# A change to a kernel

A Trainium2 kernel in raw Bass. Each change is traced through the code before it is run; then its result is given, and at the end why.

## The inputs

From the reference program:

~~~python
D_MODEL = 1024
BATCH = 1
SEQ = 512
DEPTH = 2
CHUNK = 64
MEM_LEN = 256
EPS = 1e-6
NEG_INF = -1e30
A_Q_HEADS = 8
A_KV_HEADS = 2
A_HEAD_DIM = 64
A_WINDOW = 128
A_WIN_CHUNKS = A_WINDOW // CHUNK
A_WIDTH = A_Q_HEADS * A_HEAD_DIM
B_HEADS = 4
B_KEY_DIM = 128
B_VAL_DIM = 128
B_WIDTH = B_HEADS * B_VAL_DIM
ROT_BASE = 10000.0
C_WIDTH = D_MODEL
C_CONV = 3
X_HEADS = 4
X_HEAD_DIM = D_MODEL // X_HEADS
EVEN_SPLITS = (A_WIDTH,
               A_KV_HEADS * A_HEAD_DIM,
               A_KV_HEADS * A_HEAD_DIM,
               A_WIDTH,
               B_HEADS * B_KEY_DIM,
               B_HEADS * B_KEY_DIM,
               B_WIDTH,
               B_WIDTH)
EVEN_IN = sum(EVEN_SPLITS)
EVEN_SPLIT_POINTS = tuple(int(p) for p in np.cumsum(EVEN_SPLITS)[:-1])
MIX_WIDTH = A_WIDTH + B_WIDTH
ODD_IN = 4 * C_WIDTH
N_EVEN = (DEPTH + 1) // 2
N_ODD = DEPTH // 2
DEPTH_2 = 1
POOL_WINDOWS = (2, 4, 8, 16)
POOL_GROUPS = 4
POOL_GROUP_DIM = D_MODEL // 8
MLA_HEADS = 8
def setup_inputs(seed=0):
    out = dict(first_inputs(seed))
    for name, value in second_inputs(seed + 1).items():
        if name != "x":
            out[name + "_2"] = value
    return out
def setup_inputs(seed=0):
    import zlib
    import numpy as np
    out = dict(_drawn_inputs(seed))
    spreads = {}
    factors = {'e_norm': 3.01,
     'e_sink': 64.0,
     'o_norm': 2.917,
     'o_conv_b': 3.846,
     'c_norm': 8.0,
     'c_mem_norm': 8.0,
     'gate_b_2': 6.28,
     'q_norm_g_2': 5.214,
     'kv_norm_g_2': 5.827,
     'mem_norm_g_2': 8.0,
     'b_router_group_2': 64.0,
     'b_router_expert_2': 31.384,
     'pool_scale_2': 8.0,
     'ffn_norm_g_2': 4.813}
    for name, (base, spread) in spreads.items():
        noise = np.random.default_rng([zlib.crc32(name.encode()), seed]).standard_normal(out[name].shape)
        drawn = base * np.exp(spread * noise) if base else spread * noise
        out[name] = __import__('jax').numpy.asarray(drawn.astype(out[name].dtype))
    for name, factor in factors.items():
        out[name] = (out[name] * factor).astype(out[name].dtype)
    return out
~~~

## The kernel

This version passes the check below. Parts that the changes do not touch are left out, as marked.

~~~python
from contextlib import ExitStack
import numpy as np
import concourse.bass as bass
from concourse import mybir
F32 = mybir.dt.float32
F32R = mybir.dt.float32r
I32 = mybir.dt.int32
U32 = mybir.dt.uint32
ALU = mybir.AluOpType
ACT = mybir.ActivationFunctionType
AX = mybir.AxisListType
P = 128
T = 512
TT = T // P
D = 1024
KT = D // P
MEM = 256
MT = MEM // P
# ... lines 19 to 22 left out
BANKS = 4
# ... lines 24 to 58 left out
UNIT0, ACC0, RELEASE = {}, {}, []
_u = _a = _used = 0
for _name, _n, _accs, _ends in STREAM:
    UNIT0[_name], ACC0[_name] = _u, _a
    for _i in range(_n):
# ... lines 64 to 67 left out
        if _ends == "turned":
            RELEASE.append(("full", _a + (5, 6, 4)[_i]))
        elif _ends == "each" or _i == _n - 1:
            RELEASE.append(("full", _done))
# ... lines 72 to 91 left out
def build(nc, stream, x_in, mem_in, mem2_in, vectors, tables, decay, window, causal, pool_edge, positions, ident_in,
          router_w, router_b, iota_in, slot_in, before_in, w_gu, w_dn, out):
    ctx = ExitStack()
    with ctx:
        def sb(name, shape, dt=F32):
            return ctx.enter_context(nc.sbuf_tensor(name, shape, dt))
        def sem(name):
            return ctx.enter_context(nc.semaphore(name))
        X = sb("X", [P, KT, T])
        xa_hi = sb("xa_hi", [P, KT, T], F32R)
# ... lines 102 to 107 stand in the diff
        RB = sb("RB", [P, T])
        RBm = sb("RBm", [P, MEM])
        sq = sb("sq", [P, 2, T])
        ident = sb("ident", [P, P])
        ones = sb("ones", [P, P])
        vec = sb("vec", [P, N_VECTORS])
        root = sb("root", [P, 4])
        rc = sb("rc", [P, 4])
        rcm = sb("rcm", [P, 4])
# ... lines 117 to 125 left out
        snk = sb("snk", [P, 4, 2])
        esnk = sb("esnk", [P, 4, 2])
        rcp = sb("rcp", [P, 4, 2])
        sb("line_b", [P, 2 * HALF_LINE])
        before_experts = ExitStack()
        def early(name, shape, dt=F32):
            return before_experts.enter_context(nc.sbuf_tensor(name, shape, dt))
# ... lines 133 to 138 stand in the diff
        ex_rings = sb("ex_rings", [P, 3 * RING * D])
        ex_low = sb("ex_low", [P, KT * T])
        ex_raw = sb("ex_raw", [P, TT, D])
        def ps(name, shape):
            return ctx.enter_context(nc.psum_tensor(name, shape, F32))
        G = ps("G", [P, BANKS, T])
        S = ps("S", [P, 2, T])
        TR = ps("TR", [P, T])
# ... lines 147 to 149 left out
        def A(lo, *shape):
            n = int(np.prod(shape))
            v = arena[:, lo:lo + n]
            if len(shape) == 2:
                v = v.rearrange("p (a b) -> p a b", a=shape[0])
            return v
        mem_hi = cm_hi[:, 0:KT * MEM].rearrange("p (a b) -> p a b", a=KT)
        mem_lo = cm_lo[:, 0:KT * MEM].rearrange("p (a b) -> p a b", a=KT)
        lat_hi = cm_hi[:, :].rearrange("p (a b) -> p a b", a=5)
        lat_lo = cm_lo[:, :].rearrange("p (a b) -> p a b", a=5)
# ... lines 160 to 163 left out
        full = sem("acc_full")
        evac = sem("acc_evacuated")
# ... lines 166 to 176 left out
        y_high = sem("y_high")
        y_low = sem("y_low")
        s_full = sem("score_full")
        s_max = sem("score_max")
        s_exp = sem("score_exp")
        s_norm = sem("score_norm")
        t_full = sem("prob_t")
# ... lines 184 to 189 stand in the diff
        av_t = sem("first_values_t")
        av_up = sem("first_values_ready")
        rsq = sem("ret_square")
        rsum = sem("ret_sum")
        rroot = sem("ret_root")
        gated = sem("ret_gated")
        vec_land = sem("vectors_landed")
# ... lines 197 to 263 left out
        for name, n, w, split, kind in NORMS:
# ... lines 265 to 269 left out
            if kind:
                cols += kind != "wide"
                bcs += kind != "cols only"
                diags += kind == "cols"
                roots += 1
                before_it = (bc_full, bcs) if kind == "wide" else (col_full, cols)
# ... lines 276 to 297 left out
        av = arena[:, 0:1024].rearrange("p (t h d) -> p t h d", t=TT, h=2)
        rot4 = A(6144, 4, T)
        bv = A(4096, 4, T)
        swaP, swaPT = A(6144, 2, T), A(7168, 2, T)
        decayT = A(1024, 4, T)
        retSD = A(6144, 4, T)
        ret_root, ret_rinv = [A(3072, T), sq[:, 1, :]], A(3584, T)
# ... lines 305 to 312 stand in the diff
        krope = A(1024, 2, T)
        cos2, sin2 = A(2048, T), A(2560, T)
        cosq, sinq = A(3072, T), A(3584, T)
        rope_pos, rope_cos, rope_sin, rope_ang, rope_turns = A(9216, T), A(9216, T), A(9728, T), A(10240, T), A(10752, T)
        kr_part = A(9216, 2, T)
        maskc = A(4096, P)
        RBf = A(4224, T)
        sumsq_f = U[:, 7, :]
# ... lines 321 to 323 left out
        qn, kn = U[:, 0:4, :], U[:, 4:8, :]
# ... lines 325 to 331 left out
        m2raw, q2 = A(2816, KT, MEM), A(3072, 4, T)
        k2t, v2t = A(5120, 4, MEM), A(6144, 2, T)
# ... lines 334 to 343 left out
        dn_w = [[[A(8192 + j * D, D) for j in range(2)], [ex_rings[:, 4096 + j * D:4096 + (j + 1) * D] for j in range(2)]],
                [[ex_rings[:, 6144 + j * D:6144 + (j + 1) * D] for j in range(2)],
                 [ex_rings[:, 8192:8192 + D], sq[:, :, :].rearrange("p a b -> p (a b)")]]]
# ... lines 347 to 349 left out
        before = A(10624, P)
# ... lines 351 to 378 left out
        def score(u, lo, hi):
            if u < SU["x0"]:
                first = ACC0["e_ag"] + u // TT
            else:
                first = 3 if u >= SU["x2"] else 1 if u >= SU["mla"] else 0
            return S[:, at(u), lo:hi] if at(u) < 2 else G[:, (first + at(u)) % BANKS, lo:hi]
# ... lines 385 to 390 left out
        def x_o(j):
            return (O[:, :], G[:, 0, :], G[:, 1, :], O[:, :], TR[:, :], G[:, 0, :], G[:, 1, :], O[:, :])[j]
# ... lines 393 to 400 left out
        def _(sp):
# ... lines 402 to 409 left out
            sp.dma_start(RBm[:, :], window).then_inc(boot, 16)
# ... lines 411 to 424 left out
            sp.wait_ge(full, ACC0["w_out"] + KT)
# ... lines 426 to 448 left out
            def stores(again):
                for f in range(KT):
                    sp.wait_ge(fin, again * KT + f + 1)
                    sp.dma_start(out[:, f, :], U[:, f, :]).then_inc(stored, 16)
# ... lines 453 to 465 left out
        def _(pool):
            nc.gpsimd.memset(ones[:, :], 1.0).then_inc(consts, 1)
            nc.gpsimd.memset(eps[:, :], EPS).then_inc(consts, 1)
            def lows(first, last):
                with pool.Fori(first // RING, last // RING) as r:
                    for s in range(RING):
                        pool.wait_ge(high, r * RING + (s + 1))
                        nc.gpsimd.tensor_tensor(lo_ring[:, s, :], w_ring[:, s, :], hi_ring[:, s, :],
                                                ALU.subtract).then_inc(low, 1)
# ... lines 475 to 489 left out
        def _(act):
            act.wait_ge(consts, 2)
            state = {"high": 0}
            def highs_through(n):
                while state["high"] <= min(n, LOADED_PADDED - 1):
                    m = state["high"]
                    act.wait_ge(landed[m % RING], 16 * (m // RING + 1))
                    if m >= RING:
                        kind, value = RELEASE[m - RING]
                        act.wait_ge(full if kind == "full" else used, value)
                    nc.scalar.activation(hi_ring[:, m % RING, :], w_ring[:, m % RING, :], ACT.Copy).then_inc(high, 1)
                    state["high"] += 1
            def unit_done(name, i):
                highs_through(UNIT0[name] + i + RING)
            def norm_tile(name, f, src, gain, dst, ready):
# ... lines 505 to 512 left out
                if split:
                    nc.scalar.activation(dst, src, ACT.Identity, scale=gain).then_inc(xhi, 1)
            def norm_root(name, width):
                w = NB[name][3]
                act.wait_ge(col_full, COL[name] + 1)
                nc.scalar.activation(root[:, 0:w // P], O[:, 0:w // P], ACT.Sqrt, bias=eps[:, :],
                                     scale=1.0 / width).then_inc(col_root, 1)
            def wide_root(name):
                act.wait_ge(bc_full, BC[name] + 1)
                nc.scalar.activation(RB[:, :], TR[:, :], ACT.Sqrt, bias=eps[:, :], scale=1.0 / D).then_inc(col_root, 1)
# ... lines 523 to 534 left out
            def copy_t(u, dst, width, shape=None):
                act.wait_ge(t_full, u + 1)
                src = TR[:, 0:width]
                if shape:
                    src = src.rearrange("p (a b) -> p a b", b=P)
                nc.scalar.activation(dst, src, ACT.Copy).then_inc(pt_ready, 1)
            def high_of(ready, src, dst):
                act.wait_ge(*ready)
                nc.scalar.activation(dst, src, ACT.Copy).then_inc(y_high, 1)
            def gate(acc, g, logits, result, func, bias=0.0):
                act.wait_ge(evac, acc + 1)
# ... lines 546 to 549 left out
            for f in range(KT):
                act.wait_ge(x_land[f], 16)
                nc.scalar.activation(xa_hi[:, f, :], X[:, f, :], ACT.Identity, scale=V("e_norm", f)).then_inc(xhi, 1)
# ... lines 553 to 586 left out
            def ret_finish(h):
                act.wait_ge(rsum, h + 1)
                nc.scalar.activation(ret_root[h % 2], ret_sums(h), ACT.Sqrt, bias=eps[:, :],
                                     scale=1.0 / P).then_inc(rroot, 1)
            def ret_high(h):
                high_of((y_ready, YB["ret"] + h + 1), e_y32[:, h % 2, :], yb_hi[:, 4 + h, :])
            for h in range(4):
                unit_done("e_bg", h)
# ... lines 595 to 603 left out
                act.wait_ge(o_full, 4 + h + 1)
# ... lines 605 to 610 left out
            def mem_norm(name, raw, landed_sem, gain, beside, first_at, later):
                for f in range(KT):
                    norm_tile(name, f, raw[:, f, :], V(gain, f), mem_hi[:, f, :], (landed_sem, 16))
                    if f == first_at:
                        unit_done(beside, 0)
                for i in range(2 + later):
                    unit_done(beside, i)
                if NB[name][2]:
                    norm_root(name, D)
                unit_done(beside, 2 + later)
                if NB[name][2]:
                    act.wait_ge(rb_ready, BC[name] + 1)
            def residual(stage, norm, gain, split=True):
                for f in range(KT):
                    unit_done(stage, f)
                    norm_tile(norm, f, X[:, f, :], V(gain, f) if gain else None, xa_hi[:, f, :],
                              (evac, ACC0[stage] + f + 1))
# ... lines 628 to 650 stand in the diff
            cross(0, "c0")
            act.dma_start(Umem, mem_in).then_inc(mem_land[1], 16)
            act.dma_start(rope_pos.bitcast(I32), positions).then_inc(pos_land, 16)
            residual("o0", "o", "o_norm")
            wide_root("o")
            for f in range(KT):
                for i in range(4):
                    unit_done("conv", 4 * f + i)
                gate(ACC0["conv"] + 4 * f + 3, GB["conv"] + f, c_gl, c_gs, ACT.Silu)
                high_of((y_ready, YB["conv"] + f + 1), c_y32[:, f % 2, :], yb_hi[:, f, :])
# ... lines 661 to 664 left out
            for i, (dst, arg) in enumerate(((cos2, rope_cos), (sin2, rope_sin))):
# ... lines 666 to 668 left out
            for f in range(KT):
                unit_done("o1", f)
                act.wait_ge(evac, ACC0["o1"] + f + 1)
                nc.scalar.activation(xa_hi[:, f, :], X[:, f, :], ACT.Identity,
                                     scale=fm_gain[:, f:f + 1]).then_inc(xhi, 1)
# ... lines 674 to 678 left out
                nc.scalar.activation(sq[:, 1, :], X[:, f, :], ACT.Square, scale=V("final1", f)).then_inc(xsq, 1)
            unit_done("kvd", 0)
            act.wait_ge(bc_full, BC["fm"] + 1)
            nc.scalar.activation(RBf, TR[:, :], ACT.Sqrt, bias=eps[:, :], scale=1.0 / D).then_inc(fm_root, 1)
            act.wait_ge(fm_mid, 1)
            nc.scalar.activation(RB[:, :], RB[:, :], ACT.Sqrt, bias=eps[:, :], scale=1.0 / D).then_inc(col_root, 1)
            unit_done("kvd", 1)
# ... lines 686 to 699 left out
            for half in range(2):
                unit_done(f"uq{half}", 0)
                def one(u):
                    exps(base + u, 1, P * (u % TT + 1), 192 ** -0.5, mP)
# ... lines 704 to 743 left out
            def branch(stage, g0, bias, last=False):
                for f in range(0, KT, 2):
# ... lines 746 to 748 left out
                    if last and f == KT - 2:
                        act.wait_ge(full, ACC0[stage] + 2 * f + 2)
# ... lines 751 to 761 left out
            for u in range(8):
                hp, t = divmod(u, TT)
# ... lines 764 to 780 left out
            def raw_rows(f):
                act.wait_ge(tr_full, f + 1)
                src = row_bank(f).rearrange("p (t n) -> p t n", t=TT)
                nc.scalar.activation(ex_raw[:, :, f * P:(f + 1) * P], src, ACT.Copy).then_inc(raw_up, 1)
            for f in range(KT):
                unit_done("w_out", f)
                norm_tile("ffn", f, X[:, f, :], None, None, (evac, ACC0["w_out"] + f + 1))
                if f == 5:
                    act.wait_ge(rk_land, 32)
                    for dst, src in ((before_r, before), (ones_r, ones[:, :])):
                        nc.scalar.activation(dst, src, ACT.Copy).then_inc(rk_tab, 1)
# ... lines 792 to 798 left out
            for t in range(TT):
                nc.scalar.activation(tok_hi[:, t, :], ex_raw[:, t, :], ACT.Copy, scale=rc[:, t:t + 1]).then_inc(tm_hi, 1)
            for t in range(TT):
                nc.scalar.activation(row32[t], ex_raw[:, t, :], ACT.Copy, scale=rc[:, t:t + 1]).then_inc(row_up, 1)
# ... lines 803 to 806 left out
            def gathered(it):
                for b in range(2):
                    act.wait_ge(ga_full, it * 4 + (b + 1))
                    nc.scalar.activation(xg[:, 2 * b:2 * b + 2, :], G[:, b, :].rearrange("p (a b) -> p a b", b=2 * P),
                                         ACT.Copy).then_inc(xg_a, 1)
            def quad(it, more=True):
# ... lines 813 to 815 left out
                def hidden_t(p):
                    act.wait_ge(ht_full, it * 2 + (p + 1))
                    nc.scalar.activation(hid_t[p], pair_bank[p][:, 0:2 * P], ACT.Copy).then_inc(ht_ready, 1)
                def result(c):
                    act.wait_ge(dn_full, it * 4 + (c + 1))
                    nc.scalar.activation(ys_hi[:, c, :], G[:, c, :], ACT.Copy,
                                         scale=wslot[:, c // 2:c // 2 + 1]).then_inc(ys_h, 1)
# ... lines 823 to 839 left out
            def final(again, added):
# ... lines 841 to 849 left out
                nc.scalar.activation(root[:, :], O[:, 0:4], ACT.Sqrt, bias=eps[:, :],
                                     scale=1.0 / D).then_inc(col_root, 1)
                for f in range(KT):
                    nc.scalar.activation(U[:, f, :], X[:, f, :], ACT.Identity, scale=V("final2", f)).then_inc(gained, 1)
# ... lines 854 to 864 left out
        def _(dve):
# ... lines 866 to 876 left out
            def norm_tile(name, f, src, gain, hi, lo):
                base, sbase, n, w, split = NB[name]
                if split:
                    dve.wait_ge(xhi, sbase + f + 1)
                    nc.vector.scalar_tensor_tensor(lo, src, gain, hi, ALU.mult, ALU.subtract).then_inc(xlo, 1)
# ... lines 882 to 902 left out
            def norm_bc(name, dst):
                i, w = BC[name], NB[name][3]
                dve.wait_ge(bc_full, i + 1)
                nc.vector.tensor_copy(dst[:, 0:w], TR[:, 0:w]).then_inc(rb_ready, 1)
                dve.wait_ge(rb_ready, i + 1)
            def wide_inverse(name):
                dve.wait_ge(col_root, ROOT[name] + 1)
                nc.vector.reciprocal(RB[:, :], RB[:, :]).then_inc(rb_ready, 1)
# ... lines 911 to 914 left out
            def take(a):
                dve.wait_ge(full, a + 1)
            def scaled(a, dst, by, w=T, done=1):
                take(a)
                nc.vector.tensor_tensor(dst, G[:, a % BANKS, 0:w], by, ALU.mult).then_inc(evac, done)
            def by_token(a, dst, col):
                take(a)
                nc.vector.tensor_scalar(dst, G[:, a % BANKS, 0:T], col, None, ALU.mult).then_inc(evac, 1)
            def rotate_pair(a, heads, cos, sin):
# ... lines 924 to 927 left out
                nc.vector.tensor_tensor(rot4[:, 3, :], pB, cos, ALU.mult).then_inc(evac, 2)
                settle()
                dve.wait_ge(evac, a + 2)
# ... lines 931 to 935 left out
            def rotated(a, cos, sin, part=sq):
# ... lines 937 to 944 left out
                ins.then_inc(evac, 1)
                settle()
                dve.wait_ge(evac, a + 1)
            def maxima(u, heads, width, scale, mask=None, mask_at=0):
# ... lines 949 to 952 left out
                else:
# ... lines 954 to 957 left out
                    part = score(u, mask_at, width)
# ... lines 959 to 962 left out
            def negative_maxima(u, width, scale, mask, sink):
                dve.wait_ge(s_full, u + 1)
                for h in range(2):
                    part = score(u, h * width, (h + 1) * width)
# ... lines 967 to 969 left out
                nc.vector.tensor_tensor(snk[:, at(u), 0:2], nb[:, at(u), 0:2], nsink[:, sink:sink + 2],
                                        ALU.subtract).then_inc(s_max, 1)
            def normalise(u, heads, width, probs, sink=False):
                dve.wait_ge(s_exp, u + 1)
                if sink:
                    do(nc.vector.tensor_tensor(den[:, at(u), 0:heads], den[:, at(u), 0:heads],
                                               esnk[:, at(u), 0:heads], ALU.add))
                do(nc.vector.reciprocal(rcp[:, at(u), 0:heads], den[:, at(u), 0:heads]))
                for h in range(heads):
                    part = prob(probs, u, h * width, (h + 1) * width)
                    ins = nc.vector.tensor_scalar(part, part, rcp[:, at(u), h:h + 1], None, ALU.mult)
                    if h < heads - 1:
                        note(ins)
                ins.then_inc(s_norm, 1)
            yl = {"high": 0, "low": 0}
            def low_of(src, hi, lo, signal):
                yl["high"] += 1
                dve.wait_ge(y_high, yl["high"])
                nc.vector.tensor_tensor(lo, src, hi, ALU.subtract).then_inc(signal, 1)
# ... lines 989 to 993 left out
            for f in range(KT):
                dve.wait_ge(xhi, f + 1)
                nc.vector.scalar_tensor_tensor(xa_lo[:, f, :], X[:, f, :], V("e_norm", f), xa_hi[:, f, :], ALU.mult,
                                               ALU.subtract).then_inc(xlo, 1)
# ... lines 998 to 1014 left out
            nc.vector.tensor_tensor(ak[64:P, 1, :], G[64:P, a % BANKS, :], RB[64:P, :], ALU.mult).then_inc(evac, 1)
# ... lines 1016 to 1036 left out
            def swa_y(j):
                g = GB["ag"] + j
                dve.wait_ge(gate_done, g + 1)
                dve.wait_ge(o_full, j + 1)
# ... lines 1041 to 1109 left out
            def residual(stage, norm, gain, beside=None, later=0):
                tiles = 0
                for f in range(KT):
                    if beside and f == 2 + later:
                        norm_cols(beside, rcm)
                    a = ACC0[stage] + f
                    take(a)
                    nc.vector.tensor_tensor(X[:, f, :], X[:, f, :], G[:, a % BANKS, :], ALU.add).then_inc(evac, 1)
                    if beside and f == 3 + later:
                        norm_bc(beside, RBm)
                    while tiles < (f if not beside or f >= 3 + later else 0) or f == KT - 1 and tiles < KT:
                        g = tiles
                        norm_tile(norm, g, X[:, g, :], V(gain, g) if gain else None, xa_hi[:, g, :], xa_lo[:, g, :])
# ... lines 1123 to 1126 left out
            def rotation_angles():
# ... lines 1128 to 1134 left out
                do(nc.vector.tensor_scalar(ang, ang, V("inv2", 0), None, ALU.mult))
                for dst, quarter in ((rope_cos, 0.25), (rope_sin, 0.0)):
                    do(nc.vector.tensor_scalar(turns, ang, 1.0 / two_pi, quarter, ALU.mult, ALU.add))
                    do(nc.vector.tensor_copy(turns_i, turns))
                    do(nc.vector.tensor_copy(turns, turns_i))
                    do(nc.vector.scalar_tensor_tensor(dst, turns, -c1, ang, ALU.mult, ALU.add))
                    do(nc.vector.scalar_tensor_tensor(dst, turns, -c2, dst, ALU.mult, ALU.add))
                    do(nc.vector.scalar_tensor_tensor(dst, turns, -c3, dst, ALU.mult, ALU.add))
# ... lines 1143 to 1169 stand in the diff
            cross(0, "c0")
            residual("o0", "o", "o_norm")
            wide_inverse("o")
            do(nc.vector.memset(c_z[:, 0:2], 0.0))
            for f in range(KT):
                a = ACC0["conv"] + 4 * f
                scaled(a, c_gb, RB[:, :])
                scaled(a + 1, c_gc, RB[:, :])
                scaled(a + 2, c_u, RB[:, :])
                dve.wait_ge(evac, a + 3)
# ... lines 1180 to 1185 left out
                scaled(a + 3, c_gl[:, g % 2, :], RB[:, :])
                dve.wait_ge(gate_done, g + 1)
                nc.vector.tensor_tensor(c_y32[:, f % 2, :], c_cv, c_gs[:, g % 2, :], ALU.mult).then_inc(y_ready, 1)
                low_of(c_y32[:, f % 2, :], yb_hi[:, f, :], yb_lo[:, f, :], y_low)
# ... lines 1190 to 1198 left out
            for f in range(KT):
                take(ACC0["o1"] + f)
                nc.vector.tensor_tensor(X[:, f, :], X[:, f, :], G[:, (ACC0["o1"] + f) % BANKS, :],
                                        ALU.add).then_inc(evac, 1)
                dve.wait_ge(xhi, split0 + f + 1)
                nc.vector.scalar_tensor_tensor(xa_lo[:, f, :], X[:, f, :], fm_gain[:, f:f + 1], xa_hi[:, f, :],
                                               ALU.mult, ALU.subtract).then_inc(xlo, 1)
# ... lines 1206 to 1217 left out
            nc.vector.tensor_tensor(RB[:, :], RB[:, :], RBf, ALU.mult).then_inc(fm_mid, 1)
            dve.wait_ge(col_root, ROOT["fm"] + 1)
            do(nc.vector.reciprocal(RB[:, :], RB[:, :]))
            nc.vector.tensor_tensor(RB[:, :], RB[:, :], RBf, ALU.mult).then_inc(rb_ready, 1)
# ... lines 1222 to 1251 left out
            def beside(n):
# ... lines 1253 to 1255 left out
                if n < TT:
                    nc.vector.tensor_scalar(vh1[:, :, n * P:(n + 1) * P], bank.rearrange("p (h d) -> p h d", h=4),
                                            rck[:, n:n + 1], None, ALU.mult).then_inc(evac, 1)
                else:
                    nc.vector.tensor_tensor(kn1[:, n - TT, :], bank, RBk, ALU.mult).then_inc(evac, 1)
            for half in range(2):
                if half:
                    dve.wait_ge(o_full, 24 + 4)
# ... lines 1264 to 1270 left out
                def top(u):
                    t = u % TT
                    maxima(base + u, 1, P * (t + 1), 192 ** -0.5, maskc, P * t)
# ... lines 1274 to 1295 left out
            for g in range(4):
# ... lines 1297 to 1303 left out
                dve.wait_ge(evac, a + 1)
# ... lines 1305 to 1314 left out
                nc.vector.tensor_tensor(y[:, 0:16], y[:, 0:16], pu[:, 16:32], ALU.subtract).then_inc(y_ready, 1)
                dve.wait_ge(y_ready, YB["pooled"] + g + 1)
            for f in range(KT):
# ... lines 1318 to 1324 left out
                nc.vector.tensor_tensor(U[:, f, :], G[:, (a + 1) % BANKS, :], b_gs[:, g % 2, :],
                                        ALU.mult).then_inc(evac, 1)
# ... lines 1327 to 1337 left out
            for g in range(4):
                a = ACC0["pool_w"] + g
                take(a)
                nc.vector.tensor_scalar(p_y32[:, g % 2, :], G[:, a % BANKS, :], V("pool_scale", g), None,
                                        ALU.mult).then_inc(evac, 1)
                low_of(p_y32[:, g % 2, :], yb_hi[:, 4 + g, :], yb_lo[:, 4 + g, :], y_low)
            def branch(stage, g0, last=False):
                for f in range(0, KT, 2):
# ... lines 1346 to 1351 left out
                    for e in range(2):
                        dve.wait_ge(gate_done, g0 + f + e + 1)
                        take(a + 2 + e)
                        nc.vector.tensor_tensor(b_tmp, G[:, (a + 2 + e) % BANKS, :], b_gs[:, (g0 + f + e) % 2, :],
                                                ALU.mult).then_inc(evac, 1)
                        dve.wait_ge(evac, a + 3 + e)
# ... lines 1358 to 1385 left out
            for f in range(KT):
                a = ACC0["w_out"] + f
                take(a)
                nc.vector.tensor_tensor(X[:, f, :], X[:, f, :], G[:, a % BANKS, :], ALU.add).then_inc(evac, 1)
                dve.wait_ge(evac, a + 1)
                nc.vector.tensor_scalar(U[:, f, :], X[:, f, :], V("ffn", f), None, ALU.mult).then_inc(rt_in, 1)
# ... lines 1392 to 1438 left out
            nc.vector.tensor_tensor(r_t[0][:, :, 0:GROUPS], lg, spread(r_s[0], GROUPS), ALU.subtract).then_inc(rt_d, 1)
            nc.vector.tensor_tensor(r_s[8].unsqueeze(2), r_top[:, :, 1:2], r_top[:, :, 0:1],
                                    ALU.subtract).then_inc(rt_d, 1)
            dve.wait_ge(m_ready, 1)
            def rows_low(t):
                dve.wait_ge(tm_hi, t + 1)
                nc.vector.scalar_tensor_tensor(tok_lo[:, t, :], ex_raw[:, t, :], rc[:, t:t + 1], tok_hi[:, t, :],
                                               ALU.mult, ALU.subtract).then_inc(tm_lo, 1)
# ... lines 1447 to 1486 left out
            nc.vector.tensor_tensor(slot_table[:, :, :, 2:5:2], by_pair, slot_table[:, :, :, 1:4:2],
                                    ALU.subtract).then_inc(tab_ready, 1)
# ... lines 1489 to 1493 left out
            def slot_tokens(it, src):
                dve.wait_ge(ix_full, it + 1)
                nc.vector.tensor_scalar(slot_token, src[:, :, 0], 1.0, 0.0, ALU.subtract, ALU.max).then_inc(ix_ready, 1)
# ... lines 1497 to 1522 left out
            def quad(it, r, before=True, more=True, squares=False, primed=False):
# ... lines 1524 to 1527 left out
                def results(p):
                    for c in range(2 * p, 2 * p + 2):
                        dve.wait_ge(ys_h, it * 4 + (c + 1))
                        nc.vector.scalar_tensor_tensor(ys_lo[:, c, :], G[:, c, :], wslot[:, p:p + 1],
                                                       ys_hi[:, c, :], ALU.mult, ALU.subtract).then_inc(ys_l, 1)
# ... lines 1533 to 1577 left out
            def final(again):
# ... lines 1579 to 1584 left out
                for f in range(KT):
                    dve.wait_ge(gained, again * KT + f + 1)
                    nc.vector.tensor_tensor(U[:, f, :], U[:, f, :], TR[:, :], ALU.mult).then_inc(fin, 1)
# ... lines 1588 to 1601 left out
        def _(pe):
            pe.wait_ge(consts, 2)
            def mm(*args, **kw):
                return nc.tensor.matmul(*args, **kw)
# ... lines 1606 to 1611 left out
            def bank_free(a):
                if a >= BANKS:
                    pe.wait_ge(evac, a - BANKS + 1)
            def unit_ready(n):
                pe.wait_ge(low, n + 1)
            def tile(name, i, hi, lo, w=T, acc=None, k0=0, k=KT, part=0, ready=None):
# ... lines 1618 to 1627 left out
                ins.then_inc(full, 1)
            def first_two(name, hi, lo, ready, cut, bank_ready=None, beside=None):
                for ks in (range(cut), range(cut, KT)):
                    for i in range(2):
# ... lines 1632 to 1643 left out
                        if ks[-1] == KT - 1:
                            ins.then_inc(full, 1)
            def piece(name, i, hi, lo, ks):
                n, a = UNIT0[name] + i, ACC0[name] + i
                if ks[0] == 0:
                    unit_ready(n)
                    bank_free(a)
                for kk in ks:
                    ins = three(G[:, a % BANKS, :], n, slice(kk * P, (kk + 1) * P), hi[:, kk, :], lo[:, kk, :],
                                kk == 0, kk == KT - 1)
                if ks[-1] == KT - 1:
                    ins.then_inc(full, 1)
            def wide(name, units, tiles, hi, lo, k0=0, k=KT, beside=None):
                a = ACC0[name]
                per = k // units
                for i in range(units):
                    n = UNIT0[name] + i
                    unit_ready(n)
                    for t in range(tiles):
# ... lines 1663 to 1669 left out
                        if i == units - 1:
                            ins.then_inc(full, 1)
# ... lines 1672 to 1681 left out
            def norm_bc(name):
                w = NB[name][3]
                pe.wait_ge(diag, DIAG[name] + 1)
                mm(TR[:, 0:w], ones[:, :], sq[:, 0, 0:w], start=True, stop=True).then_inc(bc_full, 1)
            def norm_wide(name):
                base, _, n, _, _ = NB[name]
                pe.wait_ge(ssq, base + n)
                mm(TR[:, :], ones[:, :], sumsq[:, :], start=True, stop=True).then_inc(bc_full, 1)
# ... lines 1690 to 1692 left out
            def transposed(u, probs, blocks):
                pe.wait_ge(s_norm, u + 1)
                if u >= 1:
                    pe.wait_ge(pt_ready, u)
                for b in range(blocks):
                    ins = nc.tensor.transpose(TR[:, b * P:(b + 1) * P], prob(probs, u, b * P, (b + 1) * P),
                                              ident[:, :])
                ins.then_inc(t_full, 1)
# ... lines 1701 to 1717 left out
            def values_by_token():
                pe.wait_ge(evac, ACC0["e_av"] + 1)
# ... lines 1720 to 1732 left out
            def swa_values(u):
                j, t = divmod(u, TT)
                pe.wait_ge(pt_ready, u + 1)
# ... lines 1736 to 1743 left out
                if t == TT - 1:
                    ins.then_inc(o_full, 1)
            pe.wait_ge(rb_ready, 1)
            pe.wait_ge(av_up, 2)
            for u in range(4):
                pe.wait_ge(evac, ACC0["e_bv"] + u + 1)
# ... lines 1750 to 1769 left out
            def ret_sum(h):
                pe.wait_ge(evac, ACC0["e_bg"] + (1 if h < 3 else 4))
# ... lines 1772 to 1774 left out
                mm(ret_sums(h), ones[:, :], sq[:, 0, :], start=True, stop=True).then_inc(rsum, 1)
            for h in range(4):
# ... lines 1777 to 1782 left out
                for jt in range(TT):
                    m = 4 * h + jt
                    pe.wait_ge(sd_ready, m + 1)
                    ins = mm(ret_o(h)[:, jt * P:T], bv[:, jt, h * P:(h + 1) * P], retSD[:, m % 4, 0:T - jt * P],
                             start=jt == 0, stop=jt == TT - 1)
                    if jt == TT - 1:
                        ins.then_inc(o_full, 1)
                    if m + 2 < 16:
                        ret_scores(m + 2)
                    if h < 3:
                        piece("e_bg", h + 1, xa_hi, xa_lo, range(2 * jt, 2 * jt + 2))
# ... lines 1794 to 1805 left out
                    if beside and f == 3 + later:
                        norm_bc(beside)
            project("e_out", yb_hi, yb_lo, YL["swa"], y_low, KT - 1, beside="m0", later=1)
            def cross(i, norm_name):
                for j in range(KT):
                    tile(f"k{i}", j, mem_hi, mem_lo, MEM)
                    if j == 2:
# ... lines 1813 to 1851 stand in the diff
            project("o0", yb_hi, yb_lo, 0, o_free, KT - 2)
            tile("conv", 0, xa_hi, xa_lo, ready=low_ready("o"))
            norm_wide("o")
            for i in range(1, 32):
                tile("conv", i, xa_hi, xa_lo)
            project("o_out", yb_hi, yb_lo, YL["conv"], y_low, KT - 1)
            cross(1, "c1")
            project("o1", yb_hi, yb_lo, 8, o_free, KT - 2)
            tile("kvd", 0, xa_hi, xa_lo, ready=low_ready("fm"))
            pe.wait_ge(ssq, NB["fm"][0] + 2 * KT)
            mm(TR[:, :], ones[:, :], sumsq[:, :], start=True, stop=True)
            mm(O[:, :], ones[:, :], sumsq_f, start=True, stop=True).then_inc(bc_full, 1)
            tile("kvd", 1, xa_hi, xa_lo)
            tile("kr", 0, xa_hi, xa_lo)
            tile("qd", 0, xa_hi, xa_lo)
            pe.wait_ge(rb_ready, BC["fm"] + 1)
            norm_cols("kvd")
            tile("qd", 1, xa_hi, xa_lo)
            norm_bc("kvd")
            tile("qd", 2, xa_hi, xa_lo)
# ... lines 1872 to 1874 left out
            for j in range(4):
                tile("uk0", 0, lat_hi, lat_lo, acc=ACC0["uk0"] + j, k0=3, k=2, part=j)
                if j == 1:
                    norm_cols("qd")
            def beside(half, p):
                if half:
                    piece("pool", p // KT, xa_hi, xa_lo, [p % KT])
                    return
                t, kk = divmod(p, 2)
                bank = G[:, beside_bank(t), :]
                if kk == 0:
                    pe.wait_ge(evac, ACC0["uv1"] + t - 1 if t else ACC0["uq0"] + 3)
                    if t == 1:
                        pe.wait_ge(evac, ACC0["uv1"])
# ... lines 1889 to 1897 left out
                if kk == 1:
                    ins.then_inc(full, 1)
            def queries(half, i):
                j, a = UQ_ORDER[i], ACC0[f"uq{half}"] + i
                if half and i == 1:
                    pe.wait_ge(evac, a - 1)
# ... lines 1904 to 1910 left out
                ins.then_inc(full, 1 if i < 5 else 3 + half)
            for half in range(2):
# ... lines 1913 to 1916 left out
                def queries_ready(u):
                    if u % 16 in (0, 2, 3, 8, 12):
                        pe.wait_ge(evac, ACC0[f"uq{half}"] + {0: 2, 2: 4, 3: 5, 8: 5, 12: 6}[u % 16])
                def scores(u):
                    h, t = divmod(u, TT)
                    hh = h % 4
                    q, w = slice(t * P, (t + 1) * P), P * (t + 1)
                    queries_ready(u)
                    scores_free(base + u)
                    s = score(base + u, 0, w)
                    keys = kn1 if half else kn
                    mm(s, qn[:, hh, q], keys[:, hh, 0:w], start=True, stop=False)
                    mm(s, qrope[:, hh // 2, q], krope[:, hh % 2, 0:w], start=False, stop=True).then_inc(s_full, 1)
# ... lines 1930 to 1934 left out
                for u in range(16 * half, 16 * half + 16):
# ... lines 1936 to 1944 left out
                    if u % TT == TT - 1:
                        h = u // TT
                        pe.wait_ge(pt_ready, base + u + 1)
# ... lines 1948 to 1952 left out
                        ins.then_inc(o_full, 1)
# ... lines 1954 to 1981 left out
            def scores2(u):
                hp, t = divmod(u, TT)
                if u in (0, 2, 3):
                    pe.wait_ge(evac, ACC0["xq"] + (2, 2, 3, 4)[u])
# ... lines 1986 to 1994 left out
            for u in range(8):
# ... lines 1996 to 1998 left out
                hp, t = divmod(u, TT)
# ... lines 2000 to 2004 left out
                if t == TT - 1:
                    pe.wait_ge(pt_ready, base + u + 1)
                    for h in range(2):
# ... lines 2008 to 2013 left out
                        ins.then_inc(o_full, 1)
# ... lines 2015 to 2024 left out
            def rows(f):
# ... lines 2026 to 2067 left out
            mm(TR[:, EXPERTS:EXPERTS + 1], before, ones[:, 0:1], start=False, stop=True).then_inc(rk_all, 1)
# ... lines 2069 to 2222 left out
def lay_out_stream(i):
# ... lines 2224 to 2251 left out
    for half in range(2):
# ... lines 2253 to 2256 left out
        cols = [q[:, h, 0:P] for h in range(4)]
# ... lines 2258 to 2282 left out
def lay_out_vectors(i):
    def cols(v):
# ... lines 2285 to 2317 left out
def kernel(**inputs):
# ... lines 2319 to 2343 left out
    args = [nc.dram_tensor(f"in_{k}_dram", v.shape, mybir.dt.from_np(v.dtype), kind="ExternalInput").ap() for k, v in arrays.items()]
# ... lines 2345 to 2353 left out
~~~

## The check

Each version is built for the chip and then run in the instruction-level simulator with its race detector on. The run must end, and the outputs must be finite and agree with the reference within bounds. A version can fail by a data race, a semaphore race, a deadlock, NaN or inf, wrong values, a read of memory that it has not written, or a refusal by the build. The simulator fills memory that was never written with NaN and refuses most reads of bytes that still belong to an earlier tile.

## Change 1, to the kernel above

~~~diff
--- before.py
+++ after.py
@@ -102,6 +102,9 @@
         xa_lo = sb("xa_lo", [P, KT, T], F32R)
         cm_hi = sb("cm_hi", [P, 5 * T], F32R)
         cm_lo = sb("cm_lo", [P, 5 * T], F32R)
+        with ExitStack() as rounded:
+            U_r = rounded.enter_context(nc.sbuf_tensor("U_r", [P, KT, T], F32R))
+            arena_r = rounded.enter_context(nc.sbuf_tensor("arena_r", [P, 11264], F32R))
         U = sb("U", [P, KT, T])
         arena = sb("arena", [P, 11264])
         sumsq = sb("sumsq", [P, T])
@@ -133,6 +136,8 @@
         w_ring = early("w_ring", [P, RING, D])
         hi_ring = early("hi_ring", [P, RING, D], F32R)
         lo_ring = early("lo_ring", [P, RING, D], F32R)
+        with ExitStack() as unrounded:
+            q_f = unrounded.enter_context(nc.sbuf_tensor("q_f", [P, KT, T], F32))
         yb_lo = early("yb_lo", [P, KT, T], F32R)
         yb_hi = early("yb_hi", [P, KT, T], F32R)
         before_experts.close()
@@ -184,6 +189,10 @@
         pt_ready = sem("prob_t_ready")
         o_full = sem("o_full")
         o_free = sem("o_free")
+        xk_high, xk_low = sem("cross_keys_high"), sem("cross_keys_low")
+        xv_high = sem("cross_values_high")
+        xq_high, xq_low = sem("cross_queries_high"), sem("cross_queries_low")
+        xpt_low = sem("cross_prob_t_low")
         dve_order = sem("dve_order")
         sd_ready = sem("decayed_ready")
         sd_full = sem("decay_scores")
@@ -305,8 +314,13 @@
         e_gs, e_y32, e_gl = A(8192, 2, T), A(9216, 2, T), A(10240, 2, T)
         bq, bk = U[:, 0:4, :], U[:, 4:8, :]
         Umem = U[:, 0:4, :].rearrange("p a (b c) -> p (a b) c", c=MEM)
-        xk, xv = A(0, KT, MEM), A(2048, 2, D)
-        xP, xPT = A(4096, 2, T), [A(5120, 4, T), A(7168, 4, T)]
+        xP, xPT = A(4096, 2, T), [arena_r[:, n:n + 4 * T].rearrange("p (a b) -> p a b", a=4) for n in (5120, 7168)]
+        xk_hi = arena_r[:, 0:2048].rearrange("p (a b) -> p a b", a=KT)
+        xv_hi = arena_r[:, 2048:4096].rearrange("p (a b) -> p a b", a=MT)
+        xk_f = U[:, 0:4, :].rearrange("p a (b c) -> p (a b) c", c=MEM)
+        xk_lo = U_r[:, 0:4, :].rearrange("p a (b c) -> p (a b) c", c=MEM)
+        xv_lo = U_r[:, 4:8, :].rearrange("p (m a) c -> p m (a c)", m=MT)
+        xPT_lo = [xa_lo[:, 0:4, :], xa_lo[:, 4:8, :]]
         c_gb, c_gc, c_u, c_z, c_cv = A(0, T), A(512, T), A(1024, T), A(1536, T + 2), A(2560, T)
         c_gl, c_gs, c_y32 = A(3072, 2, T), A(4096, 2, T), A(5120, 2, T)
         RBq, RBk = A(0, T), A(512, T)
@@ -628,23 +642,60 @@
             mem_norm("m0", Umem, mem_land[0], "m_norm0", "e_out", 1, 1)
             residual("e_out", "c0", "c_norm0")
             def cross(i, norm):
-                for name, k in ((f"k{i}", 8), (f"v{i}a", 4), (f"v{i}b", 4), (f"q{i}", 8)):
-                    for j in range(k):
-                        unit_done(name, j)
-                        if name[0] == "k" and j == 2:
-                            wide_root(norm)
+                def key_high(j):
+                    act.wait_ge(evac, ACC0[f"k{i}"] + j + 1)
+                    nc.scalar.activation(xk_hi[:, j, :], xk_f[:, j, :], ACT.Copy).then_inc(xk_high, 1)
+                def values_high(c):
+                    for m in range(MT):
+                        a = ACC0[f"v{i}" + "ab"[c]] + m
+                        act.wait_ge(full, a + 1)
+                        nc.scalar.activation(xv_hi[:, m, c * T:(c + 1) * T], G[:, a % BANKS, :], ACT.Copy,
+                                             scale=rcm[:, m:m + 1]).then_inc(xv_high, 1)
+                def query_high(j):
+                    act.wait_ge(evac, ACC0[f"q{i}"] + j + 1)
+                    nc.scalar.activation(yb_hi[:, j, :], q_f[:, j, :], ACT.Copy).then_inc(xq_high, 1)
+                for j in range(KT):
+                    unit_done(f"k{i}", j)
+                    if j == 2:
+                        wide_root(norm)
+                    if j:
+                        key_high(j - 1)
+                for c in range(2):
+                    for j in range(4):
+                        unit_done(f"v{i}" + "ab"[c], j)
+                        if c == 0 and j == 0:
+                            key_high(KT - 1)
+                    values_high(c)
+                for j in range(6):
+                    unit_done(f"q{i}", j)
+                    if j:
+                        query_high(j - 1)
+                query_high(5)
                 base = SU[f"x{i}"]
                 def one(u):
                     exps(base + u, 2, MEM, 256 ** -0.5, xP)
+                def copy_of(u):
+                    hp, t = divmod(u, TT)
+                    copy_t(base + u, xPT[hp][:, :, t * P:(t + 1) * P], T, True)
                 for u in range(3):
                     one(u)
-                for u in range(8):
-                    hp, t = divmod(u, TT)
-                    copy_t(base + u, xPT[hp][:, :, t * P:(t + 1) * P], T, True)
-                    if u + 3 < 8:
-                        one(u + 3)
-                    if u >= 4:
-                        high_of((o_full, OB[f"x{i}"] + u - 3), x_o(u - 4), yb_hi[:, u - 4, :])
+                for u in range(4):
+                    copy_of(u)
+                    if u == 0:
+                        one(3)
+                    if u == 1:
+                        unit_done(f"q{i}", 6)
+                    if u == 2:
+                        query_high(6)
+                unit_done(f"q{i}", 7)
+                query_high(7)
+                for u in range(4, 7):
+                    one(u)
+                for u in range(4, 8):
+                    copy_of(u)
+                    if u == 4:
+                        one(7)
+                    high_of((o_full, OB[f"x{i}"] + u - 3), x_o(u - 4), yb_hi[:, u - 4, :])
                 for j in range(4, KT):
                     high_of((o_full, OB[f"x{i}"] + j + 1), x_o(j), yb_hi[:, j, :])
             OB = {"x0": 8, "x1": 16, "mla": 24, "x2": 32}
@@ -1143,27 +1194,70 @@
                     do(nc.vector.tensor_scalar(dst, dst, quarter * two_pi, float(np.float32(np.pi)), ALU.add, ALU.min))
                     nc.vector.tensor_scalar(dst, dst, -float(np.float32(np.pi)), None, ALU.max).then_inc(rope_f, 1)
             def cross(i, norm):
+                def key_low(j):
+                    dve.wait_ge(xk_high, i * KT + j + 1)
+                    nc.vector.tensor_tensor(xk_lo[:, j, :], xk_f[:, j, :], xk_hi[:, j, :],
+                                            ALU.subtract).then_inc(xk_low, 1)
+                def query_low(j):
+                    dve.wait_ge(xq_high, i * KT + j + 1)
+                    nc.vector.tensor_tensor(yb_lo[:, j, :], q_f[:, j, :], yb_hi[:, j, :],
+                                            ALU.subtract).then_inc(xq_low, 1)
+                def query(j):
+                    scaled(ACC0[f"q{i}"] + j, q_f[:, j, :], RB[:, :])
                 for j in range(KT):
-                    scaled(ACC0[f"k{i}"] + j, xk[:, j, :], RBm[:, :], MEM)
+                    scaled(ACC0[f"k{i}"] + j, xk_f[:, j, :], RBm[:, :], MEM)
+                    if j:
+                        key_low(j - 1)
                     if j == 4:
                         wide_inverse(norm)
+                key_low(KT - 1)
                 for c in range(2):
                     for m in range(MT):
-                        by_token(ACC0[f"v{i}" + "ab"[c]] + m, xv[:, m, c * T:(c + 1) * T], rcm[:, m:m + 1])
+                        a = ACC0[f"v{i}" + "ab"[c]] + m
+                        part = slice(c * T, (c + 1) * T)
+                        dve.wait_ge(xv_high, 2 * MT * i + MT * c + m + 1)
+                        nc.vector.scalar_tensor_tensor(xv_lo[:, m, part], G[:, a % BANKS, :], rcm[:, m:m + 1],
+                                                       xv_hi[:, m, part], ALU.mult, ALU.subtract).then_inc(evac, 1)
                 if i:
                     rotation_angles()
-                for j in range(KT):
-                    scaled(ACC0[f"q{i}"] + j, U[:, j, :], RB[:, :])
+                for j in range(6):
+                    query(j)
+                    if j:
+                        query_low(j - 1)
+                query_low(5)
                 base = SU[f"x{i}"]
                 def top(u):
                     maxima(base + u, 2, MEM, 256 ** -0.5)
+                def prob_low(u):
+                    hp, t = divmod(u, TT)
+                    part = slice(t * P, (t + 1) * P)
+                    dve.wait_ge(pt_ready, base + u + 1)
+                    nc.vector.tensor_tensor(xPT_lo[hp][:, :, part], TR[:, :].rearrange("p (a b) -> p a b", b=P),
+                                            xPT[hp][:, :, part], ALU.subtract).then_inc(xpt_low, 1)
                 for u in range(3):
                     top(u)
-                for u in range(8):
-                    normalise(base + u, 2, MEM, xP)
-                    if u + 3 < 8:
-                        top(u + 3)
-                    if u >= 5:
+                normalise(base, 2, MEM, xP)
+                top(3)
+                for u in range(4):
+                    if u < 3:
+                        normalise(base + u + 1, 2, MEM, xP)
+                    prob_low(u)
+                    if u == 1:
+                        query(6)
+                    if u == 2:
+                        query_low(6)
+                query(7)
+                query_low(7)
+                for u in range(4, 7):
+                    top(u)
+                normalise(base + 4, 2, MEM, xP)
+                for u in range(4, 8):
+                    prob_low(u)
+                    if u == 4:
+                        top(7)
+                    if u < 7:
+                        normalise(base + u + 1, 2, MEM, xP)
+                    if u > 4:
                         low_of(x_o(u - 5), yb_hi[:, u - 5, :], yb_lo[:, u - 5, :], o_free)
                 for j in range(3, KT):
                     low_of(x_o(j), yb_hi[:, j, :], yb_lo[:, j, :], o_free)
@@ -1813,39 +1907,57 @@
                         norm_wide(norm_name)
                 wide(f"v{i}a", 4, MT, mem_hi, mem_lo)
                 wide(f"v{i}b", 4, MT, mem_hi, mem_lo)
-                for j in range(KT):
+                for j in range(6):
                     tile(f"q{i}", j, xa_hi, xa_lo)
                 base = SU[f"x{i}"]
                 ob = {0: 8, 1: 16}[i]
                 def scores(u):
                     hp, t = divmod(u, TT)
-                    if u in (0, 2, 3, 4):
-                        pe.wait_ge(evac, ACC0[f"q{i}"] + {0: 4, 2: 5, 3: 6, 4: 8}[u])
+                    if u == 0:
+                        pe.wait_ge(xk_low, (i + 1) * KT)
                     scores_free(base + u)
+                    if u in (2, 3):
+                        pe.wait_ge(evac, ACC0[f"q{i}"] + u + 3)
                     for h in range(2):
                         for d in range(2):
                             j = 2 * (2 * hp + h) + d
-                            ins = mm(score(base + u, h * MEM, (h + 1) * MEM), U[:, j, t * P:(t + 1) * P],
-                                     xk[:, j, :], start=d == 0, stop=d == 1)
+                            if t == 0:
+                                pe.wait_ge(xq_low, i * KT + j + 1)
+                            rows = slice(t * P, (t + 1) * P)
+                            for n, (q, k) in enumerate(((yb_hi, xk_hi), (yb_hi, xk_lo), (yb_lo, xk_hi))):
+                                ins = mm(score(base + u, h * MEM, (h + 1) * MEM), q[:, j, rows], k[:, j, :],
+                                         start=d == 0 and n == 0, stop=d == 1 and n == 2)
                     ins.then_inc(s_full, 1)
                 def values(j):
                     hp, h = divmod(j // 2, 2)
-                    pe.wait_ge(pt_ready, base + 4 * hp + 4)
+                    pe.wait_ge(xpt_low, i * 8 + 4 * hp + 4)
                     before = {3: 0, 5: 1, 6: 2, 7: 3}
                     if j in before:
                         pe.wait_ge(o_free, ob - 8 + before[j] + 1)
+                    cols = slice(j * P, (j + 1) * P)
                     for m in range(MT):
-                        ins = mm(x_o(j), xv[:, m, j * P:(j + 1) * P], xPT[hp][:, 2 * h + m, :],
-                                 start=m == 0, stop=m == MT - 1)
+                        for n, (v, p) in enumerate(((xv_hi, xPT), (xv_hi, xPT_lo), (xv_lo, xPT))):
+                            ins = mm(x_o(j), v[:, m, cols], p[hp][:, 2 * h + m, :], start=m == 0 and n == 0,
+                                     stop=m == MT - 1 and n == 2)
                     ins.then_inc(o_full, 1)
+                def probs_t(u):
+                    if u:
+                        pe.wait_ge(xpt_low, i * 8 + u)
+                    transposed(base + u, xP, 4)
                 for u in range(4):
                     scores(u)
-                for u in range(8):
-                    transposed(base + u, xP, 4)
-                    if u + 4 < 8:
-                        scores(u + 4)
-                    if u >= 4:
-                        values(u - 4)
+                for u in range(4):
+                    probs_t(u)
+                    half = range(u % 2 * (KT // 2), (u % 2 + 1) * (KT // 2))
+                    piece(f"q{i}", 6 + u // 2, xa_hi, xa_lo, half)
+                values(0)
+                for u in range(4, 7):
+                    scores(u)
+                probs_t(4)
+                scores(7)
+                for u in range(5, 8):
+                    values(u - 4)
+                    probs_t(u)
                 for j in range(4, KT):
                     values(j)
             cross(0, "c0")
~~~

### Trace

1. Hunks, in order.
- SBUF names: `U_r` and `arena_r` (F32R) are opened in an inner stack that closes before `U` and `arena` are allocated.
- `q_f` (F32) is opened and closed just before `yb_lo`.
- Semaphores: `xk_high`, `xk_low`, `xv_high`, `xq_high`, `xq_low`, `xpt_low`.
- Views: `xk_hi`/`xv_hi` in `arena_r` 0:4096, `xk_f`/`xk_lo` in U tiles 0:4, `xv_lo` in U tiles 4:8, `xPT` now F32R, `xPT_lo = [xa_lo[:, 0:4, :], xa_lo[:, 4:8, :]]`.
- ACT `cross`: rounds keys, values and queries, and interleaves q tiles 6 and 7.
- DVE `cross`: forms the residues `xk_lo`, `xv_lo`, `yb_lo`, `xPT_lo`.
- PE `cross`: three products for scores and values. q tiles 6 and 7 run as `piece` between the transposes of u = 0..3.

2. Aliases. `U_r` is 16 KiB and `arena_r` 44 KiB per partition. `U` and `arena` follow with the same sizes in the same order, so with released space reused the offsets match and total space does not grow. `q_f` takes the address of `yb_lo`, the next tensor of equal size. `query_low(j)` then subtracts in place at identical addresses, element for element, and has waited on `xq_high`, so ACT's read of `q_f` is over. `key_low` is in place too, after `xk_high`. Every F32R matmul operand is written under an F32R name: `xk_hi`, `xk_lo`, `xv_hi`, `xv_lo`, `yb_hi`, `yb_lo`, `xPT`, `xPT_lo`. No objection arises.

3. Are the U tiles still in use when keys are written? `Umem` is the raw memory in U[:, 0:4]. A k tile needs all eight `mem_hi`/`mem_lo` tiles, which are made from it, and DVE makes `mem_lo` itself before `scaled` writes `xk_f`. The next load, `act.dma_start(Umem, mem_in)` after `cross(0)`, follows ACT's last `high_of`, which waits for the final `o_full`. PE matmuls complete in program order (the Trainium skill, "TensorE: Matmul & The Clock Gate"), so the reads of `xk_lo` are over.

4. Values. ACT waits `full` and writes `xv_hi`. DVE waits `xv_high` at `2*MT*i + MT*c + m + 1`, which is 1..4 for i=0 and 5..8 for i=1. It then reads the same PSUM bank and increments `evac`. ACT's read is over before DVE's begins, so the two engines do not collide in that bank. The only PSUM input of that DVE instruction is G; the rest are SBUF. Legal.

5. PSUM banks for q. The old wait for u=2, `evac` at q+5, protects score bank G[2], and u=3 waits q+6 for G[3]. For these to cover the last users, tiles 4 and 5 must sit in banks 2 and 3, so tiles 6 and 7 sit in banks 0 and 1. The new waits `u + 3` are again 5 and 6, and the two late pieces go to banks 0 and 1, while scores 0..3 use S[0], S[1], G[2], G[3]. `values(1)` writes G[0] only after `scores(4)`, which waits `xq_low` for j=6 and 7. No collision.

6. TR. `probs_t(u)` waits `xpt_low >= i*8+u` and `pt_ready`, so DVE's and ACT's reads of block u-1 are done. `values(4)` writes TR and waits `xpt_low` at i*8+8, which covers u=7. Closed.

7. Reuse of `yb_hi`/`yb_lo`. Outputs 0..3 overwrite query tiles 0..3 after `o_full` of `values(0)` onward, which follows scores 0..3. Outputs 4..7 overwrite tiles 4..7 after `values(4)`, which follows `scores(7)`. Closed.

8. Deadlock? PE: probs_t(0), q6 first half, probs_t(1), q6 second half, probs_t(2), q7 first half, probs_t(3), q7 second half. DVE: norm 1, low 0, norm 2, low 1, `query(6)`, norm 3, low 2, `query_low(6)`, low 3, `query(7)`. Low 0 needs only the ACT copy of block 0. `query(6)` needs the q6 second half, which needs `xpt_low` 1, already given. ACT copies 0, 1, 2, then `query_high(6)`, which matches `query_low(6)`. In the second half, scores 4..6 precede probs_t(4), and scores(7) precedes values(1). `values(3)` waits the first `o_free`, given at DVE u=5 after prob_low(5), whose block was transposed earlier. No cycle is visible.

9. Now `xPT_lo`. Is `xa_lo` dead when DVE writes it? The late pieces still read it: `piece(f"q{i}", 6 + u // 2, xa_hi, xa_lo, half)`, whose body passes `lo[:, kk, :]` to `three`. By hand:
- u=0: `half` = 0..3, q6 takes `xa_lo[:, 0:4, 0:512]`.
- u=1: `half` = 4..7, q6 takes `xa_lo[:, 4:8, :]`.
- u=2: `half` = 0..3, q7 takes `xa_lo[:, 0:4, :]`.
- u=3: `half` = 4..7.
DVE's `prob_low(0)` has hp=0, t=0 and writes `xPT_lo[0][:, :, 0:128]`, which is `xa_lo[:, 0:4, 0:128]`. Its only waits are `pt_ready >= base+1` and DVE's own program order.

10. Is there an order from PE's u=0 piece to that write? `pt_ready` comes from `copy_t`, which waits `t_full`, incremented by the last transpose of `transposed(base, xP, 4)`. That transpose is issued before the piece. The DVE instructions ahead of it are top(3), waiting `s_full` of a score issued earlier, and normalise(1), waiting ACT's exp. None implies that the piece's matmuls have finished; their first signal is `full` after the u=1 piece, which DVE takes only in `query(6)`, after `prob_low(1)`. So PE reads and DVE writes of `xa_lo[:, 0:4, 0:128]` are unordered. The bodies of `three` and `prob` are left out, but `lo[:, kk, :]` is handed over as the low half of the split operand.

11. Does the fault go beyond a narrow window? At u=2, PE has passed `xpt_low >= 2`, so q7's first half certainly reads probability residues in columns 0:256 of `xa_lo[:, 0:4, :]` in place of activation residues. `prob_low(2)` also writes columns 256:384 unordered against that same read. The value error touches only the low term of the split and may be small. The unordered pair exists on every schedule.

12. Second half: `xPT_lo[1]` = `xa_lo[:, 4:8, :]` is written from u=4. By then DVE has taken `full` of q7 in `query(7)`, so those reads are over. Only the first half is at fault.

13. Weighing: aliases, counts, banks and the order of progress hold. The write of `xPT_lo[0]` over `xa_lo` while q6 and q7 are still being formed does not. The race comes first, at u=0 of `cross(0)`; the corrupted residues in q7 come later. The forecast is that the race detector reports `prob_low` against the q6 matmuls.

Verdict before the run: it fails with a data race (chance of passing: 4 in 100).

### Result

The version failed with a data race.

~~~text
RaceCondition: Single-core race (core 0)
WRITE(xa_lo) without proper synchronization with prior op READ(xa_lo) which is PE instruction #1495, but this WRITE is only synchronized with PE instructions through #1493.
Prior Instruction I-7662 :  PE Matmult out=[dt.float32@G_set:[[2048, 128], [1, 512]]] in=[dt.float32r@xa_lo_set:[[4096, 128], [1, 512]], dt.float32r@hi_ring_set+2048:[[3072, 128], [1, 128]]] start_tensor_calc=False stop_tensor_calc=False tile_size=(128, 128) tile_position=(0, 0) 
Current Instruction I-3481 : DVE TensorTensor wait:S[prob_t_ready]>=17 out=[dt.float32r@xa_lo_set:[[4096, 128], [512, 4], [1, 128]]] in=[dt.float32@TR_set:[[512, 128], [1, 512]], dt.float32r@arena_r_set+5120:[[11264, 128], [512, 4], [1, 128]]] op=AluOpType.subtract  update:S[cross_prob_t_low]++1
~~~

## Trying a fix

Steps 9 and 10 found it: PE #1495 is the u=0 q6 piece reading `xa_lo` tile 0, and the DVE write is `prob_low(0)`, released by `prob_t_ready` at 17, covering PE only through #1493. `xPT_lo[0]` needs storage dead before q6 and q7; `cm_lo` is, after the value projections.

~~~diff
--- before.py
+++ after.py
@@ -321,5 +321,5 @@
         xk_lo = U_r[:, 0:4, :].rearrange("p a (b c) -> p (a b) c", c=MEM)
         xv_lo = U_r[:, 4:8, :].rearrange("p (m a) c -> p m (a c)", m=MT)
-        xPT_lo = [xa_lo[:, 0:4, :], xa_lo[:, 4:8, :]]
+        xPT_lo = [cm_lo[:, 0:4 * T].rearrange("p (a b) -> p a b", a=4), xa_lo[:, 4:8, :]]
         c_gb, c_gc, c_u, c_z, c_cv = A(0, T), A(512, T), A(1024, T), A(1536, T + 2), A(2560, T)
         c_gl, c_gs, c_y32 = A(3072, 2, T), A(4096, 2, T), A(5120, 2, T)
~~~

The first half's residues now fill 2048 of the 2560 F32R columns of `cm_lo`. PE's last reads of `mem_lo` precede the q tiles that DVE has already taken, and `mem_lo` or `lat_lo` is next written after the cross block's last outputs. No space or count changes. `xPT_lo[1]` stays behind `query(7)`. The remaining risks are a left-out user of `cm_lo` and a second fault that the race hid. Chance of passing: 83 in 100.

The patched version passed the check.

The run confirms that the patch cures the fault in the simulator; it was not run on a chip. Only the `xPT_lo` line of the change is altered, the pieces keep their places between the transposes, and no wait is added. That `cm_lo` has no other user until the cross block ends rests partly on left-out lines; the pass supports it. `xPT_lo[1]` needs no mending.

## Why change 1 failed

A wait covers PE work only up to the instruction that raised its signal, and `t_full` precedes the piece; the message and the code give this rule. Before the change `xa_lo` had no second tenant here, and all q tiles preceded the scores. The overview page of the Trainium skill calls unsynchronised access a real hazard: on a chip the u=0 read may meet overwritten bytes, and by step 11 the q7 piece at u=2 does read them. The size of the error was not measured.

The trace in hindsight. The forecast was right, and steps 9 and 10 decided it. One detail of step 10 is false: the first signal behind the u=0 piece is not `full` after the u=1 piece but `t_full` of `transposed(base + 1, xP, 4)`, which PE issues between the two pieces. The verdict stands, because `probs_t(1)` waits `xpt_low` from `prob_low(0)`, so that signal comes only after the racing write.

Step 5's bank deduction rested on left-out lines for `ACC0` and `at`; the message agrees for tile 6, since its output is G at offset 0. Step 9 rested on the unseen body of `three`; the printed matmul with `xa_lo` as moving operand settles that. Step 3's "DVE makes `mem_lo` itself" also rested on lines left out.

The patched version settles the doubts about aliases, banks and waits for the simulator only. Step 11's second fault, overwritten residues read by q7, is absent there because `prob_low(0)` to `prob_low(3)` write `cm_lo`.

To carry over. When a change moves matmuls later, between other PE work, recheck every buffer those matmuls read against any new tenant of it: a writer that waits on a signal from an earlier PE instruction is not ordered by that wait behind matmuls issued after the signalling instruction.
